# Forgetting attention: per-head zero-padded Q tiles, so that the score matmuls contract over all 128 partitions

A Trainium2 kernel in raw Bass, reviewed for correctness before it was run.

## The reference

~~~python
import math
import jax
import jax.numpy as jnp
from jax import lax
import numpy as np
D_MODEL = 1024
BATCH = 1
SEQ = 512
DEPTH = 2
N_MIXERS = 2
Q_BLOCK = 128
NORM_EPS = 1e-6
FOX_HEADS = 16
FOX_HEAD_DIM = D_MODEL // FOX_HEADS
FOX_WIDTH = FOX_HEADS * FOX_HEAD_DIM
MLA_HEADS = 16
MLA_NOPE_DIM = 64
MLA_ROPE_DIM = 32
MLA_V_DIM = 64
MLA_Q_RANK = 384
MLA_KV_RANK = 256
ROPE_BASE = 10000.0
D_FF = 2816
CONV_WIDTH = 3
N_FOX_LAYERS = (DEPTH + 1) // 2
N_MLA_LAYERS = DEPTH // 2
kernel_name = 'hybrid_fox_mla_convffn_adaln'
def rms_norm(x):
    xf = x.astype(jnp.float32)
    y = xf * lax.rsqrt(jnp.mean(xf * xf, axis=-1, keepdims=True) + NORM_EPS)
    return y.astype(x.dtype)
def ada_modulation(c, w, b):
    mod = jax.nn.silu(c) @ w + b
    shift, scale, gate = jnp.split(mod[:, None, :], 3, axis=-1)
    return shift, scale, gate
def causal_mask(start, seq):
    q_pos = start + jnp.arange(Q_BLOCK)
    return q_pos[:, None] >= jnp.arange(seq)[None, :]
def masked_softmax(s, mask):
    s = jnp.where(mask, s.astype(jnp.float32), -jnp.inf)
    return jax.nn.softmax(s, axis=-1)
def causal_block_sweep(block_fn, batch, seq):
    starts = jnp.arange(seq // Q_BLOCK, dtype=jnp.int32) * Q_BLOCK
    out = lax.map(block_fn, starts)
    return jnp.moveaxis(out, 0, 1).reshape(batch, seq, -1)
def forgetting_attention(h, w_in, b_f, w_o):
    B, S, _ = h.shape
    proj = h @ w_in
    q, k, v, f_logit = jnp.split(proj, [FOX_WIDTH, 2 * FOX_WIDTH, 3 * FOX_WIDTH], axis=-1)
    q = q.reshape(B, S, FOX_HEADS, FOX_HEAD_DIM)
    k = k.reshape(B, S, FOX_HEADS, FOX_HEAD_DIM)
    v = v.reshape(B, S, FOX_HEADS, FOX_HEAD_DIM)
    log_f = jax.nn.log_sigmoid((f_logit + b_f).astype(jnp.float32))
    cum = jnp.cumsum(log_f, axis=1).transpose(0, 2, 1)
    scale = FOX_HEAD_DIM ** -0.5
    def block(start):
        qb = lax.dynamic_slice_in_dim(q, start, Q_BLOCK, axis=1)
        cq = lax.dynamic_slice_in_dim(cum, start, Q_BLOCK, axis=2)
        s = jnp.einsum('bqhd,bkhd->bhqk', qb, k).astype(jnp.float32) * scale
        s = s + (cq[..., :, None] - cum[..., None, :])
        p = masked_softmax(s, causal_mask(start, S))
        return jnp.einsum('bhqk,bkhd->bqhd', p.astype(v.dtype), v)
    o = causal_block_sweep(block, B, S)
    return o @ w_o
def apply_rope(x, cos, sin):
    half = x.shape[-1] // 2
    x1, x2 = x[..., :half], x[..., half:]
    return jnp.concatenate([x1 * cos - x2 * sin, x2 * cos + x1 * sin], axis=-1)
def latent_attention(h, w_a, g_q, g_kv, w_uq, w_ukv, w_o):
    B, S, _ = h.shape
    a = h @ w_a
    c_q, c_kv, k_rope = jnp.split(a, [MLA_Q_RANK, MLA_Q_RANK + MLA_KV_RANK], axis=-1)
    c_q = rms_norm(c_q) * g_q
    c_kv = rms_norm(c_kv) * g_kv
    q = (c_q @ w_uq).reshape(B, S, MLA_HEADS, MLA_NOPE_DIM + MLA_ROPE_DIM)
    q_nope, q_rope = q[..., :MLA_NOPE_DIM], q[..., MLA_NOPE_DIM:]
    kv = (c_kv @ w_ukv).reshape(B, S, MLA_HEADS, MLA_NOPE_DIM + MLA_V_DIM)
    k_nope, v = kv[..., :MLA_NOPE_DIM], kv[..., MLA_NOPE_DIM:]
    pos = jnp.arange(S, dtype=jnp.float32)
    inv_freq = ROPE_BASE ** (-jnp.arange(0, MLA_ROPE_DIM, 2, dtype=jnp.float32) / MLA_ROPE_DIM)
    ang = pos[:, None] * inv_freq[None, :]
    cos = jnp.cos(ang).astype(h.dtype)
    sin = jnp.sin(ang).astype(h.dtype)
    q_rope = apply_rope(q_rope, cos[:, None, :], sin[:, None, :])
    k_rope = apply_rope(k_rope, cos, sin)
    scale = (MLA_NOPE_DIM + MLA_ROPE_DIM) ** -0.5
    def block(start):
        qn = lax.dynamic_slice_in_dim(q_nope, start, Q_BLOCK, axis=1)
        qr = lax.dynamic_slice_in_dim(q_rope, start, Q_BLOCK, axis=1)
        s = jnp.einsum('bqhd,bkhd->bhqk', qn, k_nope) + jnp.einsum('bqhr,bkr->bhqk', qr, k_rope)
        p = masked_softmax(s.astype(jnp.float32) * scale, causal_mask(start, S))
        return jnp.einsum('bhqk,bkhd->bqhd', p.astype(v.dtype), v)
    o = causal_block_sweep(block, B, S)
    return o @ w_o
def conv_gated_mlp(h, w_in, conv_w, conv_b, w_out):
    S = h.shape[1]
    u = h @ w_in
    u_pad = jnp.pad(u, ((0, 0), (CONV_WIDTH - 1, 0), (0, 0)))
    y = conv_b
    for j in range(CONV_WIDTH):
        y = y + conv_w[j] * u_pad[:, j:j + S, :]
    gate, val = jnp.split(y, 2, axis=-1)
    return (jax.nn.silu(gate) * val) @ w_out
def setup_inputs(seed: int = 0) -> dict:
    key = jax.random.key(seed)
    ks = jax.random.split(key, 20)
    D = D_MODEL
    nrm = jax.random.normal
    f32 = jnp.float32
    x = nrm(ks[0], (BATCH, SEQ, D), f32)
    c = nrm(ks[1], (BATCH, D), f32)
    ada_w = nrm(ks[2], (DEPTH, 2, D, 3 * D), f32) * D ** -0.5
    ada_b = 0.02 * nrm(ks[3], (DEPTH, 2, 3 * D), f32)
    fox_w_in = nrm(ks[4], (N_FOX_LAYERS, D, 3 * FOX_WIDTH + FOX_HEADS), f32) * D ** -0.5
    fox_w_in = fox_w_in.at[..., 3 * FOX_WIDTH:].multiply(0.1)
    fox_b_f = jnp.linspace(2.0, 6.0, FOX_HEADS, dtype=f32)[None, :] + 0.1 * nrm(ks[5], (N_FOX_LAYERS, FOX_HEADS), f32)
    fox_w_o = nrm(ks[6], (N_FOX_LAYERS, FOX_WIDTH, D), f32) * FOX_WIDTH ** -0.5
    mla_w_a = nrm(ks[7], (N_MLA_LAYERS, D, MLA_Q_RANK + MLA_KV_RANK + MLA_ROPE_DIM), f32) * D ** -0.5
    mla_g_q = 1.0 + 0.02 * nrm(ks[8], (N_MLA_LAYERS, MLA_Q_RANK), f32)
    mla_g_kv = 1.0 + 0.02 * nrm(ks[9], (N_MLA_LAYERS, MLA_KV_RANK), f32)
    mla_w_uq = nrm(ks[10], (N_MLA_LAYERS, MLA_Q_RANK, MLA_HEADS * (MLA_NOPE_DIM + MLA_ROPE_DIM)), f32) * MLA_Q_RANK ** -0.5
    mla_w_ukv = nrm(ks[11], (N_MLA_LAYERS, MLA_KV_RANK, MLA_HEADS * (MLA_NOPE_DIM + MLA_V_DIM)), f32) * MLA_KV_RANK ** -0.5
    mla_w_o = nrm(ks[12], (N_MLA_LAYERS, MLA_HEADS * MLA_V_DIM, D), f32) * (MLA_HEADS * MLA_V_DIM) ** -0.5
    ffn_w_in = nrm(ks[13], (DEPTH, D, 2 * D_FF), f32) * D ** -0.5
    ffn_conv_w = nrm(ks[14], (DEPTH, CONV_WIDTH, 2 * D_FF), f32) * CONV_WIDTH ** -0.5
    ffn_conv_b = 0.02 * nrm(ks[15], (DEPTH, 2 * D_FF), f32)
    ffn_w_out = nrm(ks[16], (DEPTH, D_FF, D), f32) * D_FF ** -0.5
    final_g = 1.0 + 0.02 * nrm(ks[17], (D,), f32)
    return {'x': x, 'c': c, 'ada_w': ada_w, 'ada_b': ada_b,
            'fox_w_in': fox_w_in, 'fox_b_f': fox_b_f, 'fox_w_o': fox_w_o,
            'mla_w_a': mla_w_a, 'mla_g_q': mla_g_q, 'mla_g_kv': mla_g_kv,
            'mla_w_uq': mla_w_uq, 'mla_w_ukv': mla_w_ukv, 'mla_w_o': mla_w_o,
            'ffn_w_in': ffn_w_in, 'ffn_conv_w': ffn_conv_w, 'ffn_conv_b': ffn_conv_b,
            'ffn_w_out': ffn_w_out, 'final_g': final_g}
def reference(x, c, ada_w, ada_b, fox_w_in, fox_b_f, fox_w_o, mla_w_a, mla_g_q, mla_g_kv,
              mla_w_uq, mla_w_ukv, mla_w_o, ffn_w_in, ffn_conv_w, ffn_conv_b, ffn_w_out, final_g):
    for i in range(DEPTH):
        j = i // N_MIXERS
        shift, scale, gate = ada_modulation(c, ada_w[i, 0], ada_b[i, 0])
        h = rms_norm(x) * (1.0 + scale) + shift
        if i % N_MIXERS == 0:
            y = forgetting_attention(h, fox_w_in[j], fox_b_f[j], fox_w_o[j])
        else:
            y = latent_attention(h, mla_w_a[j], mla_g_q[j], mla_g_kv[j],
                                 mla_w_uq[j], mla_w_ukv[j], mla_w_o[j])
        x = x + gate * y
        shift, scale, gate = ada_modulation(c, ada_w[i, 1], ada_b[i, 1])
        h = rms_norm(x) * (1.0 + scale) + shift
        x = x + gate * conv_gated_mlp(h, ffn_w_in[i], ffn_conv_w[i], ffn_conv_b[i], ffn_w_out[i])
    return rms_norm(x) * final_g
_drawn_inputs = setup_inputs
def setup_inputs(seed=0):
    import zlib
    import numpy as np
    out = dict(_drawn_inputs(seed))
    spreads = {}
    factors = {'mla_g_q': 8.0, 'mla_g_kv': 8.0, 'ffn_conv_b': 3.645, 'final_g': 2.886}
    for name, (base, spread) in spreads.items():
        noise = np.random.default_rng([zlib.crc32(name.encode()), seed]).standard_normal(out[name].shape)
        drawn = base * np.exp(spread * noise) if base else spread * noise
        out[name] = jnp.asarray(drawn.astype(out[name].dtype))
    for name, factor in factors.items():
        out[name] = (out[name] * factor).astype(out[name].dtype)
    return out
~~~

## The kernel before

This version passed the check below.

Parts that the change does not touch are left out, as marked.

~~~python
from contextlib import ExitStack
import numpy as np
import concourse.bass as bass
from concourse import mybir
F32 = mybir.dt.float32
F32R = mybir.dt.float32r
BF16 = mybir.dt.bfloat16
ALU = mybir.AluOpType
ACT = mybir.ActivationFunctionType
AX = mybir.AxisListType
P = 128
D = 1024
DT = D // P
S = 512
QB = S // P
HEADS = 16
HD = 64
PAIRS = HEADS // 2
ROPE = 32
MQ = HD + ROPE
QR, KVR = 384, 256
QRT, KVRT = QR // P, KVR // P
FF = 2816
FFT = FF // P
DOWN_K = (8, 7, 7)
SUBS = 4
MODT = 3 * DT
EPS = 1e-6
FOX_SCALE = float(HD) ** -0.5
MLA_SCALE = float(MQ) ** -0.5
MASKED = -1.0e30
C_F = 0
C_FOX = 1
C_FOXO = C_FOX + 3 * PAIRS
C_UP0 = C_FOXO + DT
C_DOWN0 = C_UP0 + 2 * FFT
C_MA = C_DOWN0 + 3 * DT
C_MLA = C_MA + QRT + KVRT + 1
C_MLAO = C_MLA + 2 * HEADS
C_UP1 = C_MLAO + DT
C_DOWN1 = C_UP1 + 2 * FFT
C_END = C_DOWN1 + 3 * DT
C_UP, C_DOWN = (C_UP0, C_UP1), (C_DOWN0, C_DOWN1)
T_F = 0
T_FOX = 1
T_FOXO = T_FOX + 3 * PAIRS
T_UP0 = T_FOXO + DT
T_DOWN0 = T_UP0 + 2 * FFT
T_MA = T_DOWN0 + DT
T_MLA = T_MA + QRT + KVRT + 1
T_MLAO = T_MLA + 2 * HEADS
T_UP1 = T_MLAO + DT
T_DOWN1 = T_UP1 + 2 * FFT
T_UP, T_DOWN = (T_UP0, T_UP1), (T_DOWN0, T_DOWN1)
U_FOX, U_MLA = 0, HEADS * QB
H_FOX, H_MLA = 0, HEADS
FOX_TR = 2 * QB + 1
MLA_TR = QB + 1
R_FOX = 0
R_MLA = R_FOX + FOX_TR * PAIRS
N_SUB = (0, 1, 2, 5)
N_CKV, N_CQ, N_FINAL = 3, 4, 6
SSQ_TILES = (DT, DT, DT, KVRT, QRT, DT, DT)
SSQ_END = [sum(t + 1 for t in SSQ_TILES[:n + 1]) for n in range(len(SSQ_TILES))]
SQ_END = [sum(SSQ_TILES[:n + 1]) for n in range(len(SSQ_TILES))]
AG = 192
AGN = 3 * D // AG
AK = DT // 2
AH = 2 * AGN
V_C = 0
V_B = V_C + DT
V_GF = V_B + SUBS * MODT
V_GQ = V_GF + DT
V_GKV = V_GQ + QRT
V_ROWS = V_GKV + KVRT
# ... lines 76 to 90 left out
def build(nc, x, c, ada_w, ada_b, fox_w_in, fox_b_f, fox_w_o, mla_w_a, mla_g_q, mla_g_kv,
          mla_w_uq, mla_w_ukv, mla_w_o, ffn_w_in, ffn_conv_w, ffn_conv_b, ffn_w_out, final_g,
          rope, out):
    with ExitStack() as ctx:
        def sb(name, shape, dt):
            return ctx.enter_context(nc.sbuf_tensor(name, shape, dt))
        def sem(name):
            return ctx.enter_context(nc.semaphore(name))
        xT = sb("xT", [P, DT, S], F32)
        with nc.sbuf_tensor("first_ada", [P, 6, DT, S], F32) as room:
# ... lines 101 to 128 left out
        diag = sb("diag", [P, S], F32)
        stat = sb("stat", [P, 2, QB], F32)
        nmax = sb("nmax", [P, 8], F32)
        rsum = sb("rsum", [P, 8], F32)
        rinv = sb("rinv", [P, 8], F32)
        def bank(name):
            return ctx.enter_context(nc.psum_tensor(name, [P, S], F32))
        PJ = [bank(f"pj{i}") for i in range(2)]
        SC = [bank(f"sc{i}") for i in range(2)]
        TR = [bank(f"tr{i}") for i in range(2)]
        OV = [bank(f"ov{i}") for i in range(2)]
        def tile(g, t):
            return g[:, t * S:(t + 1) * S] if isinstance(t, int) else g[:, bass.ds(t * S, S)]
        PT0 = DT * S
        def pt_off(h, kb, b):
            return PT0 + ((kb * S + b * P) if h == 0 else ((QB - kb) * S + (b - kb) * P))
        def q_tile(g, par):
            return g[:, (13 + 2 * par) * S:(14 + 2 * par) * S]
        def k_tile(g, par):
            return g[:, (14 + 2 * par) * S:(15 + 2 * par) * S]
        def ckv_tile(g, j):
            return g[:, (18 + j) * S:(19 + j) * S]
        def v_all(g):
            return g[:, 17 * S:18 * S]
        def v_half(g, j):
            return v_all(g).rearrange("p (k d) -> p k d", d=P)[:, :, j * HD:(j + 1) * HD]
        def tr_half(bk):
            return TR[bk][:, 0:QB * HD].rearrange("p (k d) -> p k d", d=HD)
        def pt_view(g, h, b):
            o, step = (PT0 + b * P, S) if h == 0 else (PT0 + (QB - b) * S, S + P)
            return g[:, o:o + step * (b + 1)].rearrange("p (k s) -> p k s", s=step)[:, :, 0:P]
        def tr_at(u):
            return u if u == 0 else u + 1
        def pbank(w, par):
            return (T_FOX + 3 * par + w) % 2
        def ccol(l, tap, f):
            return conv[:, l, tap, f:f + 1] if isinstance(f, int) else conv[:, l, tap, bass.ds(f, 1)]
# ... lines 166 to 185 left out
        conv_in = [sem(f"conv_in{i}") for i in range(2)]
        rest_in = sem("rest_in")
        consts = sem("consts")
        pc = sem("pc")
        cols_t = sem("cols_t")
        cols_r = sem("cols_r")
        x_in = [sem(f"x_in{i}") for i in range(QB)]
        x_t = sem("x_t")
        x_e = sem("x_e")
        ada_in = [sem(f"ada_in{i}") for i in range(2)]
        ada_used = sem("ada_used")
        ada_step = sem("ada_step")
        ada0_in = [sem(f"ada0_in{i}") for i in range(6)]
        ada0_step = sem("ada0_step")
        ada0_sum = sem("ada0_sum")
        ada0_pool = sem("ada0_pool")
        gate_cols = sem("gate_cols")
        gate_ok = sem("gate_ok")
        ada_cols = sem("ada_cols")
        mod_pre = sem("mod_pre")
        mod_ok = sem("mod_ok")
        sil = sem("sil")
        sq = sem("sq")
        ssq_s = sem("ssq_s")
        mean = sem("mean")
        dev = sem("dev")
        rstd = sem("rstd")
        diag_s = sem("diag_s")
        rb = sem("rb")
        pre = sem("pre")
        h_hi = sem("h_hi")
        h_lo = sem("h_lo")
        cn_pre = sem("cn_pre")
        cn_hi = sem("cn_hi")
        cn_lo = sem("cn_lo")
        fg_d = sem("fg_d")
        fg_a = sem("fg_a")
# ... lines 223 to 259 left out
        def _(sp):
# ... lines 261 to 280 left out
            sp.dma_start(bf_sb[:, :], fox_b_f.rearrange("l h -> h l")).then_inc(rest_in, 16)
            sp.dma_start(rope_sb[HD:P, :], rope).then_inc(rest_in, 16)
            for l in range(2):
                if l == 1:
# ... lines 285 to 342 left out
        def _(pool):
# ... lines 344 to 373 left out
            for n, i in enumerate((0, 4, 5)):
                w = first_ada[:, i, :, :]
                pool.wait_ge(ada0_in[i], 16)
                coef = csil.rearrange("p (t o) -> p t o", o=1)
                pool.tensor_tensor(w, w, coef.to_broadcast([P, DT, S]), ALU.mult).then_inc(ada0_pool, 1)
                for step, half in enumerate((4, 2, 1)):
                    pool.wait_ge(ada0_pool, 4 * n + step + 1)
                    to = w[:, 0:half, :] if half > 1 else first_acc[i].rearrange("p (o s) -> p o s", o=1)
                    pool.tensor_tensor(to, w[:, 0:half, :], w[:, half:2 * half, :], ALU.add
                                       ).then_inc(ada0_pool, 1)
            def group(k, g, last):
                for half in range(2):
# ... lines 386 to 389 left out
                    coef = csil[:, half * AK:(half + 1) * AK].rearrange("p (t o) -> p t o", o=1)
                    pool.tensor_tensor(buf, buf, coef.to_broadcast([P, AK, AG]), ALU.mult).then_inc(ada_step, 1)
                    pool.wait_ge(ada_step, s0 + 1)
                    pool.tensor_tensor(buf[:, 0:2, :], buf[:, 0:2, :], buf[:, 2:4, :], ALU.add
                                       ).then_inc(ada_step, 1)
                    pool.wait_ge(ada_step, s0 + 2)
                    if half == 0:
                        pool.tensor_tensor(ada_part[:, :], buf[:, 0, :], buf[:, 1, :], ALU.add).then_inc(ada_used, 1)
                    else:
                        pool.tensor_tensor(buf[:, 0, :], buf[:, 0, :], buf[:, 1, :], ALU.add
                                           ).then_inc(ada_step, 1)
                        pool.wait_ge(ada_step, s0 + 3)
                        pool.wait_ge(ada_used, used)
                        pool.tensor_tensor(ada_acc[:, bass.ds(g * AG, AG)], ada_part[:, :], buf[:, 0, :],
                                           ALU.add).then_inc(ada_used, 1)
                    if not last:
                        pool.wait_ge(ada_used, used + 1)
                        fetch(k, g + 1, half)
            pool.wait_ge(gate_cols, 1)
            for k in range(1, SUBS):
                pool.wait_ge(ada_cols, k)
                for half in range(2):
                    fetch(k, 0, half)
                with pool.Fori(0, AGN - 1) as g:
                    group(k, g, False)
                group(k, AGN - 1, True)
        @block.scalar
        def _(act):
            def split(n0, i=0, per=0):
                kt = chunk_k(n0)
                n = i * per + n0
                act.wait_ge(raw_in[n0 % 2], landed(n0, i, per))
                if per or n0 >= 2:
                    act.wait_ge(mm, n - 1)
                act.activation(wh[:, n0 % 2, 0:kt, :], raw[:, n0 % 2, 0:kt, :], ACT.Copy).then_inc(w_hi, 1)
            def norm(n):
                act.activation(early[:, n:n + 1], eps[:, 0:1], ACT.Sqrt)
                act.wait_ge(mean, n + 1)
# ... lines 428 to 434 left out
            act.wait_ge(cols_t, 1)
            act.activation(cols[:, :], TR[0][:, 0:V_ROWS], ACT.Copy).then_inc(cols_r, 1)
            act.wait_ge(cols_r, 1)
            act.activation(csil[:, :], cols[:, V_C:V_C + DT], ACT.Silu).then_inc(sil, 1)
# ... lines 439 to 448 left out
            def taps(l):
                act.wait_ge(cols_t, l + 2)
                act.activation(conv[:, l, :, :], TR[1][:, 0:8 * FFT], ACT.Copy).then_inc(cols_r, 1)
            taps(0)
            split(0)
            norm(0)
            split(1)
            taps(1)
            modulated(0)
            split(2)
            act.wait_ge(ev_d, T_F + 1)
            act.activation(fga[2], fga[0], ACT.Abs).then_inc(ev_a, 1)
            act.wait_ge(ev_a, T_F + 1)
            act.activation(fga[3], fga[2], ACT.Exp, scale=-1.0).then_inc(fg_a, 1)
            act.wait_ge(fg_a, 1)
            act.activation(fga[4], fga[3], ACT.Ln, bias=ones[0:HEADS, 0:1]).then_inc(fg_a, 1)
            def fox_q(n, par):
                act.wait_ge(mm, n + 1)
                act.activation(q_tile(gh, par), PJ[pbank(0, par)][:, :], ACT.Copy, scale=FOX_SCALE
                               ).then_inc(ev_a, 1)
            def fox_k(n, par):
                act.wait_ge(mm, n + 1)
                act.activation(k_tile(gh, par), PJ[pbank(1, par)][:, :], ACT.Copy).then_inc(ev_a, 1)
            def fox_v(n, par):
                act.wait_ge(mm, n + 1)
                act.activation(vT[:, 0:S // 2], PJ[pbank(2, par)][:, 0:S // 2], ACT.Copy).then_inc(ev_a, 1)
            for j, take in enumerate((fox_q, fox_k, fox_v)):
                act.wait_ge(mm, C_FOX + j + 1)
                split(C_FOX + j + 2)
                take(C_FOX + j, 0)
            def exp(u, unit):
                nc_ = (u % QB + 1) * P
                act.wait_ge(nmax_s, unit + 1)
                act.activation(prob[u % 4][:, 0:nc_], SC[u % 2][:, 0:nc_], ACT.Exp,
                               bias=nmax[:, u % 8:u % 8 + 1], accum_out=rsum[:, u % 8:u % 8 + 1]
                               ).then_inc(expd, 1)
            def turned(h, b, r, bk):
                act.wait_ge(tr_r, r + 1)
                act.activation(pt_view(gh, h, b), TR[bk][:, 0:(b + 1) * P].rearrange("p (k q) -> p k q", q=P),
                               ACT.Copy).then_inc(tr_hi, 1)
            def o_take(h, t, hd):
                act.wait_ge(pv, hd + 1)
                rows = slice(h * HD, (h + 1) * HD)
                act.activation(tile(gh, t)[rows, :], OV[h][rows, :], ACT.Copy).then_inc(o_hi, 1)
            def fox_step(i, s, fill, nxt):
                j, u = s // 8, s % 8
                R = i * (2 * FOX_TR) + R_FOX
# ... lines 496 to 502 left out
                if s < 16 and u == 2:
                    act.wait_ge(tr_r, R + (FOX_TR * j + 2))
                    act.activation(v_all(gh), TR[(FOX_TR * j + 1) % 2][:, :], ACT.Copy).then_inc(tr_hi, 1)
                h = done_head(i, s)
                if u % QB == 3 and h is not None:
# ... lines 508 to 531 left out
            def latents_hi(n, done):
                for j in range(n):
                    act.wait_ge(cn_pre, done + j + 1)
                    act.activation(ckv_tile(gh, j) if n == KVRT else hh[:, j, :],
                                   tmp[:, QRT + j if n == KVRT else j, :], ACT.Copy).then_inc(cn_hi, 1)
            def residual(m, tile0, norm_n, j):
                act.wait_ge(ev_d, tile0 + 1)
                act.wait_ge(ssq_s, m + SSQ_END[norm_n - 1])
                src = xT[:, m, :] if isinstance(m, int) else xT[:, bass.ds(m, 1), :]
                act.activation(sqb[j % 2], src, ACT.Square).then_inc(ev_a, 1)
            def dense(C, T, norm_n):
                def step(i, j, nxt):
# ... lines 544 to 550 left out
            def mlp(l, norm_n):
                C, T = C_UP[l], T_UP[l]
                def pair(i, par, nxt):
                    m = i * 2 + par
                    for side, y in ((0, tmp[:, par, :]), (1, tmp[:, 2 + par, :])):
# ... lines 556 to 558 left out
                        act.activation(y, PJ[(T + j) % 2][:, :], ACT.Identity, bias=ccol(l, 3, f),
                                       scale=ccol(l, 2, f)).then_inc(ev_a, 1)
                    act.wait_ge(ev_d, i * 4 + (T + 2 * par + 1))
                    act.activation(tmp[:, par, :], tmp[:, par, :], ACT.Silu).then_inc(silu_s, 1)
                with act.Fori(0, FFT // 2 - 1) as i:
# ... lines 564 to 568 left out
                C, T = C_DOWN[l], T_DOWN[l]
# ... lines 570 to 586 left out
            for j in range(QRT + KVRT + 1):
                act.wait_ge(mm, C_MA + j + 1)
                split(C_MA + j + 2)
                if j == 0:
                    act.wait_ge(kr, 2)
                    for par in range(2):
                        act.activation(k_tile(gh, par)[HD:MQ, :], diag[HD:MQ, :], ACT.Copy
                                       ).then_inc(kr_hi if par else ev_a, 1)
                        act.activation(k_tile(gh, par)[MQ:P, :], diag[HD:MQ, :], ACT.Copy).then_inc(kr_hi, 1)
                else:
# ... lines 597 to 622 left out
            def mla_step(t, s, fill, nxt):
                j, b = s // QB, s % QB
                R = t * (2 * MLA_TR) + R_MLA
# ... lines 626 to 659 left out
            for f in range(2):
                for t in range(QB):
                    act.wait_ge(fin_t, QB * f + t + 1)
                    act.activation(xs[t][:, f * S:(f + 1) * S], SC[t % 2][:, :], ACT.Copy).then_inc(fin_e, 1)
        @block.vector
        def _(dve):
            def f32(ap):
                return ap.bitcast(F32)
            def split(n0, i=0, per=0):
                kt = chunk_k(n0)
                dve.wait_ge(w_hi, i * per + (n0 + 1))
                dve.tensor_tensor(wl[:, n0 % 2, 0:kt, :], raw[:, n0 % 2, 0:kt, :],
                                  f32(wh[:, n0 % 2, 0:kt, :]), ALU.subtract).then_inc(w_lo, 1)
            def split_after(n0, i, per, nxt):
                if nxt is None:
# ... lines 675 to 684 left out
            def norm(n):
# ... lines 686 to 690 left out
                for b in range(QB):
                    ins = dve.tensor_scalar(diag[:, b * P:(b + 1) * P], ident[:, :], stat[:, 1, b:b + 1],
                                            None, ALU.mult)
                ins.then_inc(diag_s, 1)
            def modulated(k, norm_n):
                dve.wait_ge(mod_ok, k + 1)
# ... lines 697 to 702 left out
                for kt in range(DT):
                    if kt >= 2:
                        dve.wait_ge(h_lo, DT * k + kt - 1)
                    dve.scalar_tensor_tensor(out=hpre[kt % 2], in0=xT[:, kt, :],
                                             scalar=mod[:, k, DT + kt:DT + kt + 1], in1=OV[1][:, :],
                                             op0=ALU.mult, op1=ALU.mult).then_inc(pre, 1)
                    if kt:
                        low(kt - 1)
                low(DT - 1)
            def first_modulation(i):
                dve.wait_ge(ada0_in[i], 16)
                acc = first_acc[i]
                for kt in range(DT):
                    w = first_ada[:, i, kt, :]
                    if kt == 0:
                        dve.tensor_scalar(acc, w, csil[:, 0:1], None, ALU.mult).then_inc(ada0_step, 1)
                        continue
                    dve.wait_ge(ada0_step, (DT - 1) * (i - 1) + kt)
# ... lines 721 to 745 left out
            dve.wait_ge(rest_in, 32)
            dve.tensor_scalar(fga[0], PJ[T_F % 2][0:HEADS, :], bf_sb[:, 0:1], None, ALU.add).then_inc(ev_d, 1)
            dve.wait_ge(ev_d, T_F + 1)
            dve.tensor_scalar(fga[1], fga[0], 0.0, None, ALU.min).then_inc(fg_d, 1)
            dve.wait_ge(fg_d, 2)
            dve.wait_ge(fg_a, 2)
            dve.tensor_tensor(fga[4], fga[4], fga[1], ALU.subtract).then_inc(fg_d, 1)
            dve.wait_ge(fg_d, 3)
            dve.tensor_tensor_scan(fga[0], fga[5], fga[4], 0.0, ALU.mult, ALU.add).then_inc(fg_d, 1)
            dve.wait_ge(fg_d, 4)
            dve.wait_ge(pc, 10)
            dve.tensor_copy(cum[0:HEADS, :], fga[0]).then_inc(fg_d, 1)
            dve.wait_ge(fg_d, 5)
            dve.tensor_tensor(fga[1], fga[0], cum[0:HEADS, :], ALU.subtract).then_inc(fg_d, 1)
            dve.wait_ge(fg_d, 6)
            dve.tensor_copy(fgb, fga[1]).then_inc(fg_d, 1)
            dve.wait_ge(fg_d, 7)
            dve.tensor_copy(cum[32:32 + HEADS, :], fgb).then_inc(cum_ok, 1)
            dve.tensor_tensor(fga[4], fga[1], fgb, ALU.subtract).then_inc(fg_d, 1)
            dve.wait_ge(fg_d, 8)
            dve.tensor_copy(cum[64:64 + HEADS, :], fga[4]).then_inc(cum_ok, 1)
            def fox_q(n_tile, par):
                dve.wait_ge(ev_a, n_tile + 1)
                dve.scalar_tensor_tensor(out=q_tile(gl, par), in0=PJ[pbank(0, par)][:, :], scalar=FOX_SCALE,
                                         in1=f32(q_tile(gh, par)), op0=ALU.mult, op1=ALU.subtract
                                         ).then_inc(ev_d, 1)
            def fox_k(n_tile, par):
                dve.wait_ge(ev_a, n_tile + 1)
                dve.tensor_tensor(k_tile(gl, par), PJ[pbank(1, par)][:, :], f32(k_tile(gh, par)), ALU.subtract
                                  ).then_inc(ev_d, 1)
            def fox_v(n_tile, par):
                dve.wait_ge(ev_a, n_tile + 1)
                dve.tensor_copy(vT[:, S // 2:S], PJ[pbank(2, par)][:, S // 2:S]).then_inc(ev_d, 1)
            for j, take in enumerate((fox_q, fox_k, fox_v)):
                split(C_FOX + j + 2)
                take(T_FOX + j, 0)
            dve.wait_ge(gate_cols, 1)
            dve.tensor_tensor(mod[:, 0, 2 * DT:MODT], TR[1][:, 0:DT], cols[:, V_B + 2 * DT:V_B + MODT],
                              ALU.add).then_inc(gate_ok, 1)
            def maximum(u, unit):
                nc_ = (u % QB + 1) * P
                dve.wait_ge(score, unit + 1)
                dve.tensor_reduce(nmax[:, u % 8:u % 8 + 1], SC[u % 2][:, 0:nc_], AX.X, ALU.max, negate=True
                                  ).then_inc(nmax_s, 1)
            def normalise(u, unit):
                nc_ = (u % QB + 1) * P
                c = slice(u % 8, u % 8 + 1)
                dve.wait_ge(expd, unit + 1)
                dve.reciprocal(rinv[:, c], rsum[:, c]).then_inc(rinv_s, 1)
                dve.wait_ge(rinv_s, unit + 1)
                dve.tensor_scalar(prob[u % 4][:, 0:nc_], prob[u % 4][:, 0:nc_], rinv[:, c], None,
                                  ALU.mult).then_inc(pn, 1)
            def turned(h, b, r, bk):
                dve.wait_ge(tr_hi, r + 1)
                dve.tensor_tensor(pt_view(gl, h, b), TR[bk][:, 0:(b + 1) * P].rearrange("p (k q) -> p k q", q=P),
                                  f32(pt_view(gh, h, b)), ALU.subtract).then_inc(tr_lo, 1)
            def o_take(h, t, hd):
                dve.wait_ge(o_hi, hd + 1)
# ... lines 804 to 806 left out
            def fox_step(i, s, fill, nxt):
                j, u = s // 8, s % 8
                R = i * (2 * FOX_TR) + R_FOX
# ... lines 810 to 815 left out
                if s < 16 and u == 3:
                    dve.wait_ge(tr_hi, R + (FOX_TR * j + 2))
                    dve.tensor_tensor(v_all(gl), TR[(FOX_TR * j + 1) % 2][:, :], f32(v_all(gh)),
                                      ALU.subtract).then_inc(tr_lo, 1)
                v = turned_unit(i, s)
                if v is not None and v < 16:
# ... lines 822 to 845 left out
            def residual(m, j, tile_n, bk, k, norm_n):
                g = mod[:, k, 2 * DT + m:2 * DT + m + 1] if isinstance(m, int) else \
                    mod[:, k, bass.ds(m + 2 * DT, 1)]
                dve.scalar_tensor_tensor(out=xtile(m), in0=PJ[bk][:, :], scalar=g, in1=xtile(m),
                                         op0=ALU.mult, op1=ALU.add).then_inc(ev_d, 1)
                dve.wait_ge(ev_a, tile_n + 1)
                dve.wait_ge(ssq_s, m + (SSQ_END[norm_n - 1] + 1))
                dve.tensor_tensor(ssq[:, :], ssq[:, :], sqb[j % 2], ALU.add).then_inc(ssq_s, 1)
# ... lines 854 to 864 left out
            def mlp(l, k, norm_n):
                C, T = C_UP[l], T_UP[l]
                def pair(i, par, nxt):
                    m = i * 2 + par
                    yg, yv = tmp[:, par, :], tmp[:, 2 + par, :]
                    for side, y in ((0, yg), (1, yv)):
# ... lines 871 to 873 left out
                        split_after(C + j, i, 4, nxt)
                        dve.wait_ge(ev_a, i * 4 + (T + j + 1))
                        dve.scalar_tensor_tensor(out=y[:, 1:S], in0=bk[:, 0:S - 1], scalar=ccol(l, 1, f),
                                                 in1=y[:, 1:S], op0=ALU.mult, op1=ALU.add).then_inc(tap, 1)
                        dve.wait_ge(tap, i * 4 + (2 * FFT * l + j + 1))
                        dve.scalar_tensor_tensor(out=y[:, 2:S], in0=bk[:, 0:S - 2], scalar=ccol(l, 0, f),
                                                 in1=y[:, 2:S], op0=ALU.mult, op1=ALU.add).then_inc(ev_d, 1)
                    dve.wait_ge(silu_s, m + (FFT * l + 1))
                    dve.wait_ge(ev_d, i * 4 + (T + 2 * par + 2))
                    dve.tensor_tensor(tile(gh, m), yg, yv, ALU.mult).then_inc(g_hi, 1)
                    dve.wait_ge(g_hi, m + (FFT * l + 1))
                    dve.tensor_tensor(yv, yg, yv, ALU.mult).then_inc(gate_s, 1)
                    dve.wait_ge(gate_s, m + (FFT * l + 1))
                    dve.tensor_tensor(tile(gl, m), yv, f32(tile(gh, m)), ALU.subtract).then_inc(g_lo, 1)
                with dve.Fori(0, FFT // 2 - 1) as i:
                    for par in range(2):
# ... lines 890 to 892 left out
                C, T = C_DOWN[l], T_DOWN[l]
# ... lines 894 to 981 left out
            def mla_step(t, s, fill, nxt):
                j, b = s // QB, s % QB
                R = t * (2 * MLA_TR) + R_MLA
# ... lines 985 to 1023 left out
            for kt in range(DT):
                dve.scalar_tensor_tensor(out=xT[:, kt, :], in0=xT[:, kt, :],
                                         scalar=cols[:, V_GF + kt:V_GF + kt + 1], in1=OV[1][:, :],
                                         op0=ALU.mult, op1=ALU.mult).then_inc(fin, 1)
        @block.tensor
        def _(pe):
            def product(n0, i, per, j0, j1, rh, rl, bank_, start=True, stop=True):
# ... lines 1031 to 1035 left out
                for j in range(j0, min(j1, 3 * kts)):
# ... lines 1037 to 1040 left out
                    if j == 3 * kts - 1:
                        ins.then_inc(mm, 1)
            def bank_free(tile_n):
                if not isinstance(tile_n, int) or tile_n >= 2:
                    pe.wait_ge(ev_a, tile_n - 1)
                    pe.wait_ge(ev_d, tile_n - 1)
            def h_h(kt):
                return hh[:, kt, :]
# ... lines 1049 to 1061 left out
            def norm(n, col):
                pe.wait_ge(ssq_s, SSQ_END[n])
                for b in range(QB):
                    ins = pe.matmul(OV[0][:, b:b + 1], ssq[:, b * P:(b + 1) * P], inv_n[:, col:col + 1],
                                    start=True, stop=True)
                ins.then_inc(mean, 1)
            def spread(n):
                pe.wait_ge(diag_s, n + 1)
                pe.matmul(OV[1][:, :], ones[:, :], diag[:, :], start=True, stop=True).then_inc(rb, 1)
            def modulation(k):
                pe.wait_ge(ada_used, AH * k)
                for t in range(MODT):
                    ins = pe.matmul(SC[0][:, t:t + 1], ada_acc[:, t * P:(t + 1) * P], ones[:, 0:1],
                                    start=True, stop=True)
                ins.then_inc(ada_cols, 1)
            pe.wait_ge(consts, 6)
            pe.wait_ge(vec_in, 16 * 5)
            pe.transpose(TR[0][:, 0:V_ROWS], stage[0:V_ROWS, 0, :], ident[0:V_ROWS, 0:V_ROWS]).then_inc(cols_t, 1)
            for t in range(QB):
                pe.wait_ge(x_in[t], 16)
                for f in range(2):
                    if t:
                        pe.wait_ge(x_e, 2 * t + f - 1)
                    for q in range(4):
                        kt = 4 * f + q
                        ins = pe.transpose(SC[f][:, q * P:(q + 1) * P], xs[t][:, kt * P:(kt + 1) * P],
                                           ident[:, :])
                    ins.then_inc(x_t, 1)
            def first_modulation(i):
                if i in (1, 2, 3):
                    pe.wait_ge(ada0_sum, i)
                else:
                    pe.wait_ge(ada0_pool, 4 * ((0, 4, 5).index(i) + 1))
                bank_, c0 = (TR[0], 4 * i) if i < 4 else (TR[1], 4 * i - 16)
                for q in range(4):
# ... lines 1097 to 1099 left out
            def taps(l):
                pe.wait_ge(conv_in[l], 16 * 4)
                for j in range(4):
                    ins = pe.transpose(TR[1][:, j * 2 * FFT:(j + 1) * 2 * FFT],
                                       stage[0:2 * FFT, 1 + j, :], ident[0:2 * FFT, 0:2 * FFT])
                ins.then_inc(cols_t, 1)
            taps(0)
            norm(0, 0)
            first_modulation(1)
            spread(0)
            first_modulation(0)
            first_modulation(2)
            pe.wait_ge(cols_r, 2)
            taps(1)
            first_modulation(3).then_inc(ada_cols, 1)
            two_tiles(C_F, T_F, 0)
            for j in range(1, 3):
                bank_free(T_FOX + j)
                product(C_FOX + j, 0, 0, 0, 3 * DT, h_h, h_l, PJ[(T_FOX + j) % 2])
            first_modulation(4)
            first_modulation(5).then_inc(gate_cols, 1)
            pe.wait_ge(cum_ok, 2)
            pe.wait_ge(pc, 10)
            def scores(u, unit, rows, par, b, head=None):
                nc_ = (b + 1) * P
                sc = SC[u % 2][:, 0:nc_]
                pe_wait_used(unit)
                q = slice(b * P, (b + 1) * P)
                for term in range(3):
                    pe.matmul(sc, q_tile(gl if term == 2 else gh, par)[rows, q],
                              k_tile(gl if term == 1 else gh, par)[rows, 0:nc_], start=term == 0, stop=False)
                if head is not None:
                    pe.matmul(sc, sel[:, (bass.ds(head, 1) if not isinstance(head, int) else head), :],
                              cum[:, 0:nc_], start=False, stop=False)
                pe.matmul(SC[u % 2][:, b * P:nc_], ident_b[:, :], mask_b[:, :], start=False, stop=True
                          ).then_inc(score, 1)
            def pe_wait_used(unit):
                if not isinstance(unit, int) or unit >= 2:
                    pe.wait_ge(expd, unit - 1)
            def turn(u, unit, r, bk):
                b = u % QB
                pe.wait_ge(pn, unit + 1)
                tr_free(r)
                for kb in range(b + 1):
                    ins = pe.transpose(TR[bk][:, kb * P:(kb + 1) * P] if u // QB % 2 == 0 else
                                       TR[bk][:, (b - kb) * P:(b - kb + 1) * P],
                                       prob[u % 4][:, kb * P:(kb + 1) * P], ident[:, :])
                ins.then_inc(tr_r, 1)
            def tr_free(r):
                if not isinstance(r, int) or r >= 2:
                    pe.wait_ge(tr_lo, r - 1)
            def weighted(h, r_last):
                pe.wait_ge(tr_lo, r_last + 1)
                for kb in range(QB):
                    o = pt_off(h, kb, kb)
                    n = S - kb * P
                    for term in range(3):
                        ins = pe.matmul(OV[h][:, kb * P:S], v_all(gl if term == 2 else gh)[:, kb * P:(kb + 1) * P],
                                        (gl if term == 1 else gh)[:, o:o + n],
                                        start=kb == 0 and term == 0, stop=kb == QB - 1 and term == 2)
                ins.then_inc(pv, 1)
            EARLY = 3 * (DT - 1) + 12
            def g_h(kt):
# ... lines 1163 to 1171 left out
                        pe.wait_ge(o_lo, heads + 2 * (at // 3 + 1))
                    product(C + j, 0, 0, at, at + 1, g_h, g_l, PJ[(T + j) % 2])
            def fox_step(i, s, fill):
                j, u = s // 8, s % 8
                R = i * (2 * FOX_TR) + R_FOX
                n0 = C_FOX + 3 * (j + 1)
                t0 = i * 6 + (T_FOX + 3 * (j + 1))
                if fill:
                    for w in range(3):
                        lo, hi = max(9 * u, 24 * w), min(9 * u + 9, 24 * (w + 1))
                        if lo >= hi:
                            continue
                        if lo == 24 * w:
                            bank_free(t0 + w)
                        product(n0 + w, i, 6, lo - 24 * w, hi - 24 * w, h_h, h_l, PJ[pbank(w, 1 - j)])
                if s < 16:
                    if u == 0:
                        pe.wait_ge(ev_d, t0 - 1)
                    scores(s, i * 16 + (U_FOX + s), slice(u // QB * HD, u // QB * HD + HD), j, u % QB,
                           i * 4 + s // QB)
                v = turned_unit(i, s)
                if v is not None and v < 16:
                    r = FOX_TR * (v // 8) + tr_at(v % 8)
                    turn(v, i * 16 + (U_FOX + v), R + r, r % 2)
                h = done_head(i, s)
                if u % QB == 2 and h is not None:
                    weighted(h % 2, R + (FOX_TR * (h // 2) + tr_at(h % 2 * QB + 3)))
                if s < 16 and u == 2:
                    pe.wait_ge(ev_d, t0)
                    for q in range(QB):
                        ins = pe.transpose(TR[(FOX_TR * j + 1) % 2][:, q * P:(q + 1) * P],
                                           vT[:, q * P:(q + 1) * P], ident[:, :])
                    ins.then_inc(tr_r, 1)
            for s in range(16):
                fox_step(0, s, True)
            last = PAIRS // 2 - 1
            with pe.Fori(1, last) as i:
                for s in range(16):
# ... lines 1210 to 1270 left out
            bank_free(T_MLA + 1)
            product(C_MLA + 1, 0, 0, 0, 3 * KVRT, ukv_h, ukv_l, PJ[(T_MLA + 1) % 2])
            def mla_step(t, s, fill):
                j, b = s // QB, s % QB
                R = t * (2 * MLA_TR) + R_MLA
                n0 = C_MLA + 2 * (j + 1)
                t0 = t * 4 + (T_MLA + 2 * (j + 1))
                if fill:
                    for w, (a, e, rh, rl) in enumerate(((0, 9, uq_h, uq_l), (9, 15, ukv_h, ukv_l))):
                        lo, hi = max(6 * b, a), min(6 * b + 6, e)
                        if lo >= hi:
                            continue
                        if lo == a:
                            bank_free(t0 + w)
                        product(n0 + w, t, 4, lo - a, hi - a, rh, rl, PJ[(T_MLA + w) % 2])
                if s < 8:
                    if b == 0:
                        pe.wait_ge(ev_d, t0)
                    scores(s, t * 8 + (U_MLA + s), slice(0, P), j, b)
                v = turned_unit(t, s)
                if v is not None and v < 8:
                    r = MLA_TR * (v // QB) + tr_at(v % QB)
                    turn(v, t * 8 + (U_MLA + v), R + r, (R_MLA + r) % 2)
                h = done_head(t, s)
                if b == 2 and h is not None:
                    weighted(h % 2, R + (MLA_TR * h + tr_at(3)))
                if s < 8 and b == 2:
                    for q in range(QB):
                        ins = pe.transpose(TR[(R_MLA + MLA_TR * j + 1) % 2][:, q * HD:(q + 1) * HD],
                                           vT[0:HD, q * P:(q + 1) * P], ident[0:HD, 0:HD])
                    ins.then_inc(tr_r, 1)
            for s in range(8):
                mla_step(0, s, True)
            last = HEADS // 2 - 1
            with pe.Fori(1, last) as t:
                for s in range(8):
                    mla_step(t, s, True)
# ... lines 1308 to 1318 left out
            for f in range(2):
                pe.wait_ge(fin, 4 * (f + 1))
                for t in range(QB):
                    if 4 * f + t >= 2:
                        pe.wait_ge(fin_e, 4 * f + t - 1)
                    for q in range(4):
                        ins = pe.transpose(SC[t % 2][:, q * P:(q + 1) * P], xT[:, 4 * f + q, t * P:(t + 1) * P],
                                           ident[:, :])
                    ins.then_inc(fin_t, 1)
_INS = ['x', 'c', 'ada_w', 'ada_b', 'fox_w_in', 'fox_b_f', 'fox_w_o', 'mla_w_a', 'mla_g_q', 'mla_g_kv',
        'mla_w_uq', 'mla_w_ukv', 'mla_w_o', 'ffn_w_in', 'ffn_conv_w', 'ffn_conv_b', 'ffn_w_out', 'final_g']
# ... lines 1330 to 1334 left out
def kernel(**inputs):
# ... lines 1336 to 1339 left out
    for name in _INS + ['rope']:
        a = rope_table() if name == 'rope' else np.ascontiguousarray(inputs[name])
        arrays[f"in_{name}_dram"] = a
        args.append(nc.dram_tensor(f"in_{name}_dram", a.shape, mybir.dt.from_np(a.dtype),
                                   kind="ExternalInput").ap())
    args.append(nc.dram_tensor("out_0_dram", (1, S, D), F32, kind="ExternalOutput").ap())
# ... lines 1346 to 1349 left out
~~~

## The change

The forgetting-attention scores used 64-row slices of a Q tile that held both heads of a pair. Each head now gets its own 128-row Q tile, with its 64 rows in place and the other head's rows zero, so every score matmul contracts over the full K tile and the zero rows remove the other head. The zeros are written once by GpSimd after the first modulation has finished with the shared memory, and ScalarE and VectorE afterwards rewrite only the live halves. The second head's tiles occupy slots 18 and 19 of `gh` and `gl`, which the latent attention uses only later.

~~~diff
--- before.py
+++ after.py
@@ -143,8 +143,10 @@
         def pt_off(h, kb, b):
             return PT0 + ((kb * S + b * P) if h == 0 else ((QB - kb) * S + (b - kb) * P))
         def q_tile(g, par):
             return g[:, (13 + 2 * par) * S:(14 + 2 * par) * S]
+        def q_pad(g, par, j):
+            return q_tile(g, par) if j == 0 else g[:, (18 + par) * S:(19 + par) * S]
         def k_tile(g, par):
             return g[:, (14 + 2 * par) * S:(15 + 2 * par) * S]
         def ckv_tile(g, j):
             return g[:, (18 + j) * S:(19 + j) * S]
@@ -200,8 +202,9 @@
         ada0_sum = sem("ada0_sum")
         ada0_pool = sem("ada0_pool")
         gate_cols = sem("gate_cols")
         gate_ok = sem("gate_ok")
+        pad_ok = sem("pad_ok")
         ada_cols = sem("ada_cols")
         mod_pre = sem("mod_pre")
         mod_ok = sem("mod_ok")
         sil = sem("sil")
@@ -405,8 +408,14 @@
                     if not last:
                         pool.wait_ge(ada_used, used + 1)
                         fetch(k, g + 1, half)
             pool.wait_ge(gate_cols, 1)
+            for g in (gh, gl):
+                for par in range(2):
+                    for j in range(2):
+                        pool.memset(q_pad(g, par, j)[(1 - j) * HD:(2 - j) * HD, :].bitcast(F32), 0.0
+                                    ).then_inc(pad_ok, 1)
+            pool.wait_ge(pad_ok, 8)
             for k in range(1, SUBS):
                 pool.wait_ge(ada_cols, k)
                 for half in range(2):
                     fetch(k, 0, half)
@@ -463,16 +472,20 @@
             act.wait_ge(fg_a, 1)
             act.activation(fga[4], fga[3], ACT.Ln, bias=ones[0:HEADS, 0:1]).then_inc(fg_a, 1)
             def fox_q(n, par):
                 act.wait_ge(mm, n + 1)
-                act.activation(q_tile(gh, par), PJ[pbank(0, par)][:, :], ACT.Copy, scale=FOX_SCALE
-                               ).then_inc(ev_a, 1)
+                for j in range(2):
+                    rows = slice(j * HD, (j + 1) * HD)
+                    ins = act.activation(q_pad(gh, par, j)[rows, :], PJ[pbank(0, par)][rows, :], ACT.Copy,
+                                         scale=FOX_SCALE)
+                ins.then_inc(ev_a, 1)
             def fox_k(n, par):
                 act.wait_ge(mm, n + 1)
                 act.activation(k_tile(gh, par), PJ[pbank(1, par)][:, :], ACT.Copy).then_inc(ev_a, 1)
             def fox_v(n, par):
                 act.wait_ge(mm, n + 1)
                 act.activation(vT[:, 0:S // 2], PJ[pbank(2, par)][:, 0:S // 2], ACT.Copy).then_inc(ev_a, 1)
+            act.wait_ge(ada0_pool, 3 * 4)
             for j, take in enumerate((fox_q, fox_k, fox_v)):
                 act.wait_ge(mm, C_FOX + j + 1)
                 split(C_FOX + j + 2)
                 take(C_FOX + j, 0)
@@ -765,11 +778,14 @@
             dve.wait_ge(fg_d, 8)
             dve.tensor_copy(cum[64:64 + HEADS, :], fga[4]).then_inc(cum_ok, 1)
             def fox_q(n_tile, par):
                 dve.wait_ge(ev_a, n_tile + 1)
-                dve.scalar_tensor_tensor(out=q_tile(gl, par), in0=PJ[pbank(0, par)][:, :], scalar=FOX_SCALE,
-                                         in1=f32(q_tile(gh, par)), op0=ALU.mult, op1=ALU.subtract
-                                         ).then_inc(ev_d, 1)
+                for j in range(2):
+                    rows = slice(j * HD, (j + 1) * HD)
+                    ins = dve.scalar_tensor_tensor(out=q_pad(gl, par, j)[rows, :], in0=PJ[pbank(0, par)][rows, :],
+                                                   scalar=FOX_SCALE, in1=f32(q_pad(gh, par, j)[rows, :]),
+                                                   op0=ALU.mult, op1=ALU.subtract)
+                ins.then_inc(ev_d, 1)
             def fox_k(n_tile, par):
                 dve.wait_ge(ev_a, n_tile + 1)
                 dve.tensor_tensor(k_tile(gl, par), PJ[pbank(1, par)][:, :], f32(k_tile(gh, par)), ALU.subtract
                                   ).then_inc(ev_d, 1)
@@ -1119,16 +1135,17 @@
             first_modulation(4)
             first_modulation(5).then_inc(gate_cols, 1)
             pe.wait_ge(cum_ok, 2)
             pe.wait_ge(pc, 10)
-            def scores(u, unit, rows, par, b, head=None):
+            pe.wait_ge(pad_ok, 8)
+            def scores(u, unit, par, b, head=None):
                 nc_ = (b + 1) * P
                 sc = SC[u % 2][:, 0:nc_]
                 pe_wait_used(unit)
                 q = slice(b * P, (b + 1) * P)
                 for term in range(3):
-                    pe.matmul(sc, q_tile(gl if term == 2 else gh, par)[rows, q],
-                              k_tile(gl if term == 1 else gh, par)[rows, 0:nc_], start=term == 0, stop=False)
+                    pe.matmul(sc, q_pad(gl if term == 2 else gh, par, 0 if head is None else u // QB % 2)[:, q],
+                              k_tile(gl if term == 1 else gh, par)[:, 0:nc_], start=term == 0, stop=False)
                 if head is not None:
                     pe.matmul(sc, sel[:, (bass.ds(head, 1) if not isinstance(head, int) else head), :],
                               cum[:, 0:nc_], start=False, stop=False)
                 pe.matmul(SC[u % 2][:, b * P:nc_], ident_b[:, :], mask_b[:, :], start=False, stop=True
@@ -1186,10 +1203,9 @@
                         product(n0 + w, i, 6, lo - 24 * w, hi - 24 * w, h_h, h_l, PJ[pbank(w, 1 - j)])
                 if s < 16:
                     if u == 0:
                         pe.wait_ge(ev_d, t0 - 1)
-                    scores(s, i * 16 + (U_FOX + s), slice(u // QB * HD, u // QB * HD + HD), j, u % QB,
-                           i * 4 + s // QB)
+                    scores(s, i * 16 + (U_FOX + s), j, u % QB, i * 4 + s // QB)
                 v = turned_unit(i, s)
                 if v is not None and v < 16:
                     r = FOX_TR * (v // 8) + tr_at(v % 8)
                     turn(v, i * 16 + (U_FOX + v), R + r, r % 2)
@@ -1285,9 +1301,9 @@
                         product(n0 + w, t, 4, lo - a, hi - a, rh, rl, PJ[(T_MLA + w) % 2])
                 if s < 8:
                     if b == 0:
                         pe.wait_ge(ev_d, t0)
-                    scores(s, t * 8 + (U_MLA + s), slice(0, P), j, b)
+                    scores(s, t * 8 + (U_MLA + s), j, b)
                 v = turned_unit(t, s)
                 if v is not None and v < 8:
                     r = MLA_TR * (v // QB) + tr_at(v % QB)
                     turn(v, t * 8 + (U_MLA + v), R + r, (R_MLA + r) % 2)
~~~

## The check

The check is the build for the chip, then a run in the instruction-level simulator with its race detector on. The run must end, and the outputs must be finite and agree with the reference within bounds. The ways it can end:

A. it passes
B. a data race: two accesses to the same memory (SBUF, PSUM or DRAM) that nothing orders, a PSUM bank conflict among them
C. a semaphore race: a wait that different increments can meet, or an increment or clear that is not ordered with a wait and can change what the wait sees
D. deadlock or hang: instructions wait on each other for ever, whether the build finds the cycle, the simulator stops, or the run times out
E. NaN or inf turns up in an output or on the way
F. wrong values: finite, but they differ from the reference by more than the check allows
G. a read of memory that was never written or still holds another tile's data, or an access out of bounds
H. the build refuses the kernel: no space, an operand or instruction that the hardware rules do not allow, or a check of the builder such as low-precision accumulation
I. the chip stops the program with an error

## The review, before the run

**Tile map.** Each of `gh` and `gl` needs 22 tiles, because `tile(gh, m)` runs over `FFT`. In the fox phase outputs take 0–7, both `pt_off` layouts take 8–12, Q takes 13/15, K takes 14/16 and V takes 17. `q_pad(g, par, 1)` takes 18/19. The only other named user of these is `ckv_tile`, in latent attention, after the first MLP has rewritten the buffers. No SBUF is added.

**Row halves.** For j=0 the memset covers rows 64–128 and `fox_q` writes 0–64. For j=1 the memset covers rows 0–64 and `fox_q` writes 64–128. These are disjoint partitions, so the memsets need no order against `fox_q` on ACT or DVE. Later `fox_q` calls never touch the zero halves, so one fill lasts for all pairs. DVE reads back only the rows that ACT wrote.

**Aliasing with `first_ada`.** This is the riskiest place. The room is 6×16 KiB, and `gh`+`gl` (88 KiB) very likely reuse it. If `gh` comes first, `gl` tile 13 starts at 70 KiB (slot 4) and `gl` tile 18 at 80 KiB (slot 5). GpSimd reduces slots 0, 4 and 5.
- ACT now waits `ada0_pool >= 3 * 4`. Three slots times four increments is 12, so the wait covers the last read.
- DVE's first `gl` Q write follows `ev_a` from that `fox_q`, so it inherits the order.
- Slots 1–3 are finished before `mm` reaches 2, since PE waited on `ada0_sum` up to 3 earlier in its stream.
- The memsets follow `gate_cols`, raised by `first_modulation(5)` after PE has consumed all six sums.

**Fill against use.** Eight memsets each raise `pad_ok` by 1. PE waits for 8 before any score, and GpSimd waits for the same 8. The count is exact and there is one incrementing engine.

**Deadlock.** GpSimd reaches 12 on `ada0_pool` using only the DMA loads and `csil`, as far as the visible code shows. ACT produces `csil` well before its new wait. PE raises `gate_cols` before waiting on `pad_ok`. A cycle through ACT's new wait would need GpSimd's slot loads or reductions to wait for something ACT does only after it, such as `split(3)`. The lines that issue the loads are hidden, but the six slots are separate and need no such wait.

**Reuse across pairs.** The next Q product for a given `par` completes at u=2 of the following pair, since 24 steps at nine per unit end there. All earlier scores on that `par` precede that `mm` in PE order. Tile 18+par therefore has the same lifetime as the old Q tile, in unrolled and looped trips alike.

**Grouped increments.** `fox_q` issues two instructions and increments only on the second, so `ev_a` and `ev_d` counts are unchanged. The DVE `diag` loop already publishes four writes this way. ScalarE is also strict FIFO, per the Trainium skill's "PSUM — Partial Sum Buffer".

**Indices.** `u` is `s` in 0..15, so `u // QB % 2` is the head within the pair, equal to the old `s % 8 // QB`. Head 0 is not `None`, so it takes the fox path. Latent attention passes no head, gets `q_tile` and all rows, and is unchanged.

**Numerics and initialisation.** Both K halves are written in full before the scores, so the padding adds zero times finite values. The three hi/lo terms, the forget term and the mask are the same.

**Operand rules.** Starts at 0 and 64 with 64 rows already appear elsewhere. The DVE operation has one PSUM and one SBUF tensor input.

**Least trusted.** The fill writes an F32R tile through `.bitcast(F32)`. A build rule demanding that every producer of an F32R matmul operand be typed F32R would refuse it. No visible line of the earlier version writes `gh` or `gl` that way. Zero is exact in either type, so only a build rule could object. Second is a hidden scratch alias on tiles 18/19. `fga` looks unlikely, because its constant row `fga[5]` must be in place before the scan and would more naturally be filled outside the room.

Chances: A 0.75, B 0.07, C 0.01, D 0.04, E 0.01, F 0.03, G 0.02, H 0.06, I 0.01.

Forecast: A

## The result

The version passed the check. It also gave the right result on a Trainium2 chip.

## An earlier try

An earlier version of this change failed with a data race:

~~~text
RaceCondition: Single-core race (core 0)
WRITE(gh) without proper synchronization with prior op READ(first_ada) which is Pool instruction #34, but this WRITE is only synchronized with Pool instructions through #31.
Prior Instruction I-524 :  PL TensorTensor wait:S[ada0_pool]>=6 out=[dt.float32@first_ada_set+16384:[[24576, 128], [1, 1024]]] in=[dt.float32@first_ada_set+16384:[[24576, 128], [1, 1024]], dt.float32@first_ada_set+17408:[[24576, 128], [1, 1024]]] op=AluOpType.add  update:S[ada0_pool]++1
Current Instruction I-876 : ACT Activation out=[dt.float32r@gh_set+730112:[[11264, 64], [1, 512]]] in=[dt.float32@pj1_set+32768:[[512, 64], [1, 512]], 0, 0.125, 0] func=ActivationFunctionType.Copy  update:S[ev_a]++1
~~~

From that version to this one:

~~~diff
--- before.py
+++ after.py
@@ -408,18 +408,19 @@
                     if not last:
                         pool.wait_ge(ada_used, used + 1)
                         fetch(k, g + 1, half)
             pool.wait_ge(gate_cols, 1)
             for g in (gh, gl):
                 for par in range(2):
                     for j in range(2):
                         pool.memset(q_pad(g, par, j)[(1 - j) * HD:(2 - j) * HD, :].bitcast(F32), 0.0
                                     ).then_inc(pad_ok, 1)
+            pool.wait_ge(pad_ok, 8)
             for k in range(1, SUBS):
                 pool.wait_ge(ada_cols, k)
                 for half in range(2):
                     fetch(k, 0, half)
                 with pool.Fori(0, AGN - 1) as g:
                     group(k, g, False)
                 group(k, AGN - 1, True)
         @block.scalar
         def _(act):
@@ -477,18 +478,19 @@
                     ins = act.activation(q_pad(gh, par, j)[rows, :], PJ[pbank(0, par)][rows, :], ACT.Copy,
                                          scale=FOX_SCALE)
                 ins.then_inc(ev_a, 1)
             def fox_k(n, par):
                 act.wait_ge(mm, n + 1)
                 act.activation(k_tile(gh, par), PJ[pbank(1, par)][:, :], ACT.Copy).then_inc(ev_a, 1)
             def fox_v(n, par):
                 act.wait_ge(mm, n + 1)
                 act.activation(vT[:, 0:S // 2], PJ[pbank(2, par)][:, 0:S // 2], ACT.Copy).then_inc(ev_a, 1)
+            act.wait_ge(ada0_pool, 3 * 4)
             for j, take in enumerate((fox_q, fox_k, fox_v)):
                 act.wait_ge(mm, C_FOX + j + 1)
                 split(C_FOX + j + 2)
                 take(C_FOX + j, 0)
             def exp(u, unit):
                 nc_ = (u % QB + 1) * P
                 act.wait_ge(nmax_s, unit + 1)
                 act.activation(prob[u % 4][:, 0:nc_], SC[u % 2][:, 0:nc_], ACT.Exp,
                                bias=nmax[:, u % 8:u % 8 + 1], accum_out=rsum[:, u % 8:u % 8 + 1]
~~~

## Which parts matter

Each of these was run through the same check:

- the change without its part at lines 467 to 475 (from `act.activation(q_tile(gh, par), PJ[pbank(0, par)][:, :], ACT.Copy, sca`) of the kernel before: failed with a data race ("RaceCondition: Single-core race (core 0) / READ(gh) without proper synchronization with prior op WRITE(first_ada) that updates ada0_in4 to 16, but this READ only waited on ada0_in4 >= 0. The prior op is SDMA packets on SWDGE queue 0 (qPoolDynamic) engines 0,1,2,3,4,5,6,7,8,9,10,11,12,13,14,15 (#4 on engine 0). / Prior Instruction I-484 :  PL DMACopy out=[dt.float32@first_ada_set+16384:[[24576, 128], [512, 8], [1, 512]]] in=[dt.float32@in_ada_w_dram_set+2048:[[3072, 128], [393216, 8], [1, 512]]] queue=qPoolDynamic mode=Copy oob_is_err=True cce_op=AluOpTyp")
- the change without its part at lines 1123 to 1130 (from `def scores(u, unit, rows, par, b, head=None):`) of the kernel before: was refused by the build ("AssertionError: matmul output partition dimension mismatch: expected 1 (lhsT free dimension), but got 128 /   line 1044, in build: @block.tensor /   line 1221, in _: fox_step(0, s, True)")

## Why

The change holds because every early access to the new Q tiles is ordered behind the first modulation's accesses to `first_ada`, which shares bytes with at least tile 18 of `gh`.

**Tile 18 of `gh` against slot 4.** The earlier try decides this. Its write is at `gh_set+730112` with a partition step of 11264. That is partition 64 plus 9216 elements, and 9216 is 18 × 512, so it is the live half of `q_pad(gh, 0, 1)`. The prior read is at element 16384 of `first_ada`, which is 4 × `DT * S`, slot 4. It carries `wait:S[ada0_pool]>=6`, which is `4 * n + step + 1` with n = 1 and step = 1, the second add of slot 4.

As far as the printed lines show, ACT was ordered behind these Pool reductions only through PE, whose `mm` it waits on. Before the first fox products, PE had waited on `ada0_pool` only in `first_modulation(0)`, for 4. `first_modulation(4)` and `first_modulation(5)` come after those products. The racing add raises the count to 7, three instructions after the one that raised it to 4, and the tool names #34 against #31. The two counts agree.

The line `act.wait_ge(ada0_pool, 3 * 4)` closes the gap. Three slots raise the semaphore four times each, so 12 means that Pool has finished with all of them. A wait for 4 would repeat what `mm` already gave. A wait for 8 would cover slot 4; whether 8 suffices was not run.

**DVE behind ACT.** `fox_q` on DVE waits on `ev_a`, so it inherits ACT's wait. The run without lines 467 to 475 drops both ACT's write of tile 18 and the inserted wait. It then fails on a `READ(gh)` against the DMA that loaded slot 4. The reader is not printed. It is most likely DVE's `in1=f32(q_pad(gh, par, j)[rows, :])`, since PE stands behind `pad_ok`, and Pool had itself waited for that load. The run removes two things at once, so the earlier try is the cleaner evidence for the wait.

**One increment for two writes.** ACT and DVE each increment after the second half only. The counts stay as before, and the detector accepted the first half as covered. An increment on both halves would raise `ev_a` too fast, and consumers would start early (not run).

**The zeros.** The memset covers rows `(1 - j) * HD` to `(2 - j) * HD`, and `fox_q` writes the other 64 rows, so the two never overlap. Eight fills meet `pe.wait_ge(pad_ok, 8)`. Each sum over 128 rows then adds only zeros for the other head. Later pairs rewrite live halves only. Filling the live half instead would leave stale bytes in the contraction (not run).

**Latent attention.** Without a head, `scores` picks index 0, and `q_pad` returns `q_tile` with all rows, as before. The run without lines 1123 to 1130 was refused for a shape. The old definition received the new argument list, so `j` became `rows` and selected one partition. It shows that the definition and its calls must change together, and nothing about the padding.

**Not settled.** The need for `pool.wait_ge(pad_ok, 8)` is not shown: it was added together with ACT's wait, and the reported race concerns only the latter. PE's own `pad_ok` wait was never tested alone, because the run without it stopped in the build. Where `gl` lies relative to the slots is not printed.

## On a chip

The version gave the right result on a Trainium2 chip, but one right result does not prove an ordering; for that the detector's pass and the waits in the code are the evidence. The Trainium skill's "GPSIMD Engine Reference" says that consecutive Pool instructions are no barrier between its cores, and here PE waits for all eight completion increments of the memsets.

## The review in hindsight

The forecast was right, and the step that decided it was "ACT now waits `ada0_pool >= 3 * 4`. Three slots times four increments is 12". The review put the `first_ada` alias at the head of the risks, and the earlier try failed exactly there.

The map it drew was wrong in detail. It wrote "If `gh` comes first, `gl` tile 13 starts at 70 KiB (slot 4) and `gl` tile 18 at 80 KiB (slot 5)". The tool shows `gh` tile 18 over slot 4, so `gh` does not begin where the room begins. The allocation lines are left out, and the review said "very likely". The conclusion survived because the wait covers every slot that Pool reduces, wherever the tiles fall.

It could also have worked out what `mm` alone gave ACT. The printed PE order shows that only `first_modulation(0)` had waited on `ada0_pool` before the first products, and only for 4. That shows why the added line is necessary, where the review shows only that it is sufficient.

The `.bitcast(F32)` fill, named as least trusted, was accepted by the build.

## What to carry to other kernels

When a change puts new tiles into space that an earlier phase used as scratch, list every engine and DMA that touched those bytes. Then check that each engine's first access to the new tiles, read or write, is ordered behind each of them. An order on a third engine's work, inherited through another engine, reaches only as far as that other engine had waited, directly or through others, before it raised the semaphore: here `mm` carried `ada0_pool` to 4, while the racing add raised it to 7. Where one compute engine alone raises the semaphore, count its increments in program order and take the threshold from the last access, not the first.
